# A change to a kernel

A Trainium2 kernel in raw Bass. Each change is traced through the code before it is run; then its result is given, and at the end why.

## The inputs

From the reference program:

~~~python
D_MODEL = 1024
BATCH = 1
SEQ = 512
DEPTH = 2
CHUNK = 64
N_MIXERS = 2
N_CONV_LAYERS = (DEPTH + 1) // 2
N_SSD_LAYERS = DEPTH // 2
N_MOD = 6
EPS = 1e-6
SC_WIDTH = 3
M_EXPAND = 2
M_D_INNER = M_EXPAND * D_MODEL
M_HEAD_DIM = 64
M_N_HEADS = M_D_INNER // M_HEAD_DIM
M_N_GROUPS = 8
M_HEADS_PER_GROUP = M_N_HEADS // M_N_GROUPS
M_D_STATE = 128
M_CONV_WIDTH = 4
M_CONV_DIM = M_D_INNER + 2 * M_N_GROUPS * M_D_STATE
M_IN_DIM = M_D_INNER + M_CONV_DIM + M_N_HEADS
SSD_CHUNK = CHUNK
D_FF = -(-8 * D_MODEL // (3 * 256)) * 256
DEPTH_2 = 1
HEAD_DIM = 64
A_HEADS = 8
A_KV_HEADS = 2
A_WINDOW = 128
B_HEADS = 8
B_KV_GROUPS = 2
CMP_BLOCK = 32
CMP_STRIDE = 16
CMP_HIDDEN = 256
SLC_BLOCK = 64
SLC_TOPK = 16
NSA_WINDOW = 512
NUM_BUCKETS = 32
MAX_DISTANCE = 128
D_FF_2 = 2816
CONV_WIDTH = 3
Q_BLOCK = 128
NEG = -1e30
BIG = 1e30
A_Q_DIM = A_HEADS * HEAD_DIM
A_KV_DIM = A_KV_HEADS * HEAD_DIM
B_Q_DIM = B_HEADS * HEAD_DIM
B_KV_DIM = B_KV_GROUPS * HEAD_DIM
def setup_inputs(seed=0):
    out = dict(first_inputs(seed))
    for name, value in second_inputs(seed + 1).items():
        if name != "x":
            out[name + "_2"] = value
    return out
def setup_inputs(seed=0):
    import zlib
    import numpy as np
    out = dict(_drawn_inputs(seed))
    spreads = {}
    factors = {'m_conv_b': 7.031,
     'm_d': 3.149,
     'm_norm_g': 8.0,
     'norm_mix_2': 8.0,
     'attn_sinks_2': 64.0,
     'cmp_pos_k_2': 8.0,
     'cmp_pos_v_2': 11.042,
     'norm_ffn_2': 4.268,
     'conv_b_2': 8.0}
    for name, (base, spread) in spreads.items():
        noise = np.random.default_rng([zlib.crc32(name.encode()), seed]).standard_normal(out[name].shape)
        drawn = base * np.exp(spread * noise) if base else spread * noise
        out[name] = __import__('jax').numpy.asarray(drawn.astype(out[name].dtype))
    for name, factor in factors.items():
        out[name] = (out[name] * factor).astype(out[name].dtype)
    return out
~~~

## The kernel

This version passes the check below. Parts that the changes do not touch are left out, as marked.

~~~python
from contextlib import ExitStack
import numpy as np
import concourse.bass as bass
from concourse import mybir
F32 = mybir.dt.float32
F32R = mybir.dt.float32r
ACT = mybir.ActivationFunctionType
ALU = mybir.AluOpType
AX = mybir.AxisListType
P = 128
S = 512
NT = S // P
D = 1024
KD = D // P
# ... lines 15 to 17 left out
RING = 4
CH = 8
NEG = -1e30
GROUPS = 8
HPG = 4
HEADS = GROUPS * HPG
GSTEP = 6
PACK = 1280
OFF_COL = {0: (512, 384), 2: (896, 128), 1: (1024, 256)}
CMP, STRIDE = 32, 16
NCMP = (S - CMP) // STRIDE + 1
WB = 1024
TB = 896
WA = 384
TA = 256
BUCKETS = 32
CHUNKS = dict(a_in=24, a_out=8, f_in0=44, f_out0=32, m_in=1 + GROUPS * GSTEP, m_out=16,
              f_in1=44, f_out1=32, w_in=33 + 8, up=8, w_out=8, g_in=44, g_out=32)
TILES = dict(a_in=24, a_out=8, f_in0=44, f_out0=8, m_in=1 + GROUPS * GSTEP, m_out=8,
             f_in1=44, f_out1=8, w_in=33, up=16, w_out=8, g_in=44, g_out=8)
INS = dict(a_in=8, a_out=8, f_in0=8, f_out0=22, m_in=8, m_out=16, f_in1=8, f_out1=22, w_in=8,
           up=8, w_out=8, g_in=8, g_out=22)
def starts(sizes):
    at, out = 0, {}
# ... lines 42 to 50 left out
C0, NCH = starts(CHUNKS)
T0, _ = starts(TILES)
I0, _ = starts(INS)
VCOLS = dict(c=8, ada_b=96, norm_g=64, a_conv=24, m_conv=128, m_conv_b=32, m_norm=16, m_d=16,
             pos_k=16, pos_v=16, norm_mix=8, norm_ffn=8, norm_final=8, g_conv=132, g_conv_b=44)
V0, NV = starts(VCOLS)
# ... lines 57 to 62 left out
def program(nc, io):
    with ExitStack() as ctx:
        def sem(name):
            return ctx.enter_context(nc.semaphore(name))
        def sb(name, shape, dt=F32):
            return ctx.enter_context(nc.sbuf_tensor(name, shape, dt))
# ... lines 69 to 72 left out
        vec = sb("vec", [P, NV])
        kst = sb("kst", [P, NK])
        ones = sb("ones", [P, P])
        mod = sb("mod", [P, 96])
        csil = sb("csil", [P, KD])
        ncol = sb("ncol", [P, 4, 2, KD])
        zcol = sb("zcol", [P, 1])
# ... lines 80 to 90 stand in the diff
        def V(name, j):
            if isinstance(j, int):
                return vec[:, V0[name] + j:V0[name] + j + 1]
            return vec[:, bass.ds(V0[name] + j, 1)]
        def view(at, name, shape, dt=F32):
            with ExitStack() as v:
                if at:
                    v.enter_context(nc.sbuf_tensor(f"pad_{name}", [P, at // 4], F32))
                return v.enter_context(nc.sbuf_tensor(name, shape, dt))
        KB = 1024
        H = 0
        G = 32 * KB
        h_hi = view(H, "h_hi", [P, KD, S], F32R)
        h_lo = view(H + 16 * KB, "h_lo", [P, KD, S], F32R)
# ... lines 105 to 113 stand in the diff
        cg = view(G + 12 * KB, "cg", [P, 2, S])
        zg = view(G + 16 * KB, "zg", [P, 2, 2, S])
        csb = view(G + 24 * KB, "csb", [P, 2, PACK])
        eb = view(G + 34 * KB, "eb", [P, 2, PACK])
        cbm = view(G + 76 * KB, "cbm", [P, PACK])
# ... lines 119 to 133 left out
        qst = view(G + 83 * KB, "qst", [P, 2, S])
        gates = view(G + 87 * KB, "gates", [P, NT, 24])
        sinkb = view(G + 87 * KB + 384, "sinkb", [P, 8])
        stat = view(G + 87 * KB + 448, "stat", [P, 4, 8, NT])
        blk = view(G + 64 * KB, "blk", [P, 16, 2, NCMP])
# ... lines 139 to 147 stand in the diff
        raw_in = [sem(f"raw_in{s}") for s in range(RING)]
# ... lines 149 to 159 stand in the diff
        y_scaled = sem("y_scaled")
        gate_out, prod_out = sem("gate_out"), sem("prod_out")
        dt_lin, dt_exp, a_exp, cs_ready, cs_out, tokT_done, tok_ready = (
            sem(n) for n in ("dt_lin", "dt_exp", "a_exp", "cs_ready", "cs_out", "tokT_done", "tok_ready"))
        grp_ready, xT_done, xdt_done, cb_done, cbm_dve, cbm_act = (
            sem(n) for n in ("grp_ready", "xT_done", "xdt_done", "cb_done", "cbm_dve", "cbm_act"))
        csb_in = [sem("csb_in0"), sem("csb_in1")]
        seg_done, exp_done, m_done, y_done, y_evac, yt_done, gsq_out, gacc, gsum, gstd, y32_out = (
            sem(n) for n in ("seg_done", "exp_done", "m_done", "y_done", "y_evac", "yt_done", "gsq_out", "gacc",
                             "gsum", "gstd", "y32_out"))
        vt_done, v_out = sem("vt_done"), sem("v_out")
        tbl_in, hot_sum, brow_out, brow_wr, rows_wr, sink_in, w2_in = (
            sem(n) for n in ("tbl_in", "hot_sum", "brow_out", "brow_wr", "rows_wr", "sink_in", "w2_in"))
        bias_in = [sem("bias_in0"), sem("bias_in1")]
        kc_in, blk_out, blk_split, blk_ready, hid_out, cmp_sum, cmp_out = (
            sem(n) for n in ("kc_in", "blk_out", "blk_split", "blk_ready", "hid_out", "cmp_sum", "cmp_out"))
        q_st, score_done, soft_done, pexp_done, pn_done, tr_done, pt_done, pv_done = (
            sem(n) for n in ("q_st", "score_done", "soft_done", "pexp_done", "pn_done", "tr_done", "pt_done", "pv_done"))
        block = ctx.enter_context(nc.Block())
        def tile(t, j):
# ... lines 180 to 185 stand in the diff
            return (tb[:, 0, :], tb[:, 1, :], ta[:, 0, :], ta[:, 1, :])[i]
        def prob_buf(u):
            return (ta[:, 0, :], ta[:, 1, :], sq[:, 0, :], sq[:, 1, :])[u % 4]
        def turn(c, it, n):
            return c // RING + it * (n // RING)
        class Chain:
            def __init__(self, eng, steps):
                self.eng, self.steps, self.v, self.it, self.per = eng, steps, 0, 0, 0
            def loop(self, it, per):
                self.it, self.per, self.base = it, per, self.v
# ... lines 196 to 200 left out
                self.v += 1
                ins.then_inc(self.steps, 1)
                return self.v
            def wait(self, v):
# ... lines 205 to 211 stand in the diff
                s = c % RING
                if c >= RING:
                    sp.wait_ge(lo_ready, c - RING + 1 + it * n)
                dst = raw[:, s].rearrange("p k m -> p (k m)")[:, 0:cols]
                sp.dma_start(dst, src).then_inc(raw_in[s], 16)
            def at(w, i):
# ... lines 218 to 244 stand in the diff
                if j >= 6:
                    sp.wait_ge(brow_wr, 16)
                    for hh in range(8 * (j - 6), 8 * (j - 5)):
                        n0, w = (0, WB) if hh >= 8 else (WB, WA)
                        dst = io["rows"][hh, 0:P * (w + 1)].rearrange("(p w) -> p w", p=P)[:, 0:w]
                        sp.dma_start(dst, io["brow"][hh:hh + 1, n0:n0 + w].broadcast_to([P, w])).then_inc(rows_wr, 16)
            def uniform(name):
                n = CHUNKS[name]
                with sp.Fori(0, n // RING) as it:
                    for u in range(RING):
                        load(at(io[name], it * RING + u), C0[name] + u, it, RING)
                for u in range(n - n % RING, n):
                    load(io[name][u], C0[name] + u)
            def pairs(name):
                with sp.Fori(0, 2) as it:
                    for m in range(4):
                        for u in range(4):
# ... lines 262 to 287 stand in the diff
            chunks(0, 0, 40, CHUNKS["f_in0"])
            pairs("f_out0")
            def mixer_weights(i, it=0, n=0):
                load(at(io["m"], i + it * n), C0["m_in"] + i, it, n)
            def decay_row(r, h, first=False):
                if not first:
                    sp.wait_ge(exp_done, h - 1)
                src = io["cs"][h:h + 1, :] if isinstance(h, int) else io["cs"][bass.ds(h, 1), :]
                sp.dma_start(csb[:, r % 2, :], src.broadcast_to([P, PACK])).then_inc(csb_in[r % 2], 16)
# ... lines 297 to 306 left out
            sp.wait_ge(cs_ready, 1)
# ... lines 308 to 336 left out
        def _(pool):
# ... lines 338 to 347 left out
        def _(pe):
            PRODUCTS = ((whi, "hi"), (whi, "lo"), (wlo, "hi"))
            def chunk(c, it, n, bank, ktiles, k0, xs, first, last, wait_in=None):
                s = c % RING
                pe.wait_ge(lo_ready, c + 1 + it * n)
                for kk in range(ktiles):
                    k = k0 + kk
                    if wait_in is not None:
                        pe.wait_ge(in_ready, wait_in + k + 1)
                    for i, (w, part) in enumerate(PRODUCTS):
                        mm = nc.tensor.matmul(psum[bank][:], w[:, s, kk, :], xs[part == "lo"][:, k, :],
                                              start=first and kk == 0 and i == 0,
                                              stop=last and kk == ktiles - 1 and i == 2)
                mm.then_inc(chunk_done, 1)
            def bank_of(t, it=0, n=0):
                b = t % 4
                if t >= 4:
                    pe.wait_ge(bank_free[b], t // 4 + it * (n // 4))
                return b
# ... lines 367 to 372 stand in the diff
                for k in range(KD):
                    pe.wait_ge(in_ready, I0[name] + k + 1)
                    for i in range(2):
                        for j, (w, part) in enumerate(PRODUCTS):
                            mm = nc.tensor.matmul(psum[banks[i]][:], w[:, (C0[name] + u + i) % RING, k, :],
                                                  (h_hi, h_lo)[part == "lo"][:, k, :],
                                                  start=k == 0 and j == 0, stop=k == KD - 1 and j == 2)
                        if k == KD - 1:
                            mm.then_inc(chunk_done, 1)
# ... lines 382 to 388 left out
            def column_sums(n):
                pe.wait_ge(acc_done, KD * (n + 1))
                nc.tensor.matmul(psum[4][:], ones[:], acc[:], start=True, stop=True).then_inc(sum_done, 1)
            def x_sums(n):
# ... lines 393 to 417 stand in the diff
                    else:
                        pe.wait_ge(brow_out, j)
# ... lines 420 to 434 stand in the diff
                if n == 0:
                    with pe.Fori(0, 4) as it:
                        two("f_in0", 0, it, 8)
# ... lines 438 to 445 stand in the diff
                else:
                    with pe.Fori(0, 11) as it:
                        two("f_in1", 0, it, 4)
                        for u in range(2, 4):
                            single("f_in1", u, it, 4, wait=False)
# ... lines 451 to 456 left out
            def ssd_sum(g):
                pe.wait_ge(gacc, g + 1)
                nc.tensor.matmul(psum[6][:], ones[:], sq[:, 0, :], start=True, stop=True).then_inc(gsum, 1)
            def ssd_turn(g, p):
                pe.wait_ge(grp_ready, 4 * (g + 1))
                for f in range(2):
                    for i in range(NT):
                        mm = nc.tensor.transpose(psum[4 + f][:, i * P:(i + 1) * P], xg[:, p, f, i * P:(i + 1) * P], ident)
                mm.then_inc(xT_done, 1)
            def ssd_cb(g, p):
# ... lines 467 to 470 left out
                for i, b, col in ((0, 5, 0), (2, 5, 384), (1, 6, 0)):
                    n = OFF_COL[i][1]
                    mm = nc.tensor.matmul(psum[b][:, col:col + n], bg[:, p, i * P:(i + 1) * P], cg[:, p, (i + 1) * P:S],
                                          start=True, stop=True)
                mm.then_inc(cb_done, 1)
            def ssd_y(g, r, h):
# ... lines 477 to 479 left out
                for i in range(NT):
                    w = xdt[:, i, r // 2, 64 * (r % 2):64 * (r % 2) + 64]
                    mm = nc.tensor.matmul(bank[rows, i * P:(i + 1) * P], w, eb[:, r % 2, i * P:(i + 1) * P],
                                          start=i == 0, stop=i == NT - 1, skip_group_check=True)
                    if i in OFF_COL:
                        at, n = OFF_COL[i]
                        mm = nc.tensor.matmul(bank[rows, (i + 1) * P:S], w, eb[:, r % 2, at:at + n],
# ... lines 487 to 513 left out
            for i in range(NT):
                nc.tensor.transpose(psum[4][:, i * HEADS:(i + 1) * HEADS], cs[:, i * P:(i + 1) * P], ident[0:HEADS, 0:HEADS])
                mm = nc.tensor.transpose(psum[5][:, i * HEADS:(i + 1) * HEADS], dts[:, 6, i * P:(i + 1) * P], ident[0:HEADS, 0:HEADS])
# ... lines 517 to 536 left out
            def compress(i):
                kv, m, half = i // 4, i // 2 % 2, i % 2
# ... lines 539 to 579 left out
            with pe.Fori(0, 4) as r:
# ... lines 581 to 599 left out
                def turn_probs(u):
# ... lines 601 to 606 left out
                    if kind == "C":
                        for i in range(NT):
                            mm = nc.tensor.transpose(bank[0:NCMP, i * P:(i + 1) * P], sp_[:, i * 32:i * 32 + NCMP], ident)
                    else:
                        k0, k1 = span(kind, qt)
                        for i in range((k1 - k0) // P):
                            mm = nc.tensor.transpose(bank[:, i * P:(i + 1) * P], sp_[:, i * P:(i + 1) * P], ident)
                    mm.then_inc(tr_done, 1)
                def values(u):
# ... lines 616 to 620 left out
                    if kind == "C":
                        mm = nc.tensor.matmul(bank[rows, :], vcmp[0:NCMP, 64 * e:64 * e + 64], pt[0:NCMP, :],
                                              start=True, stop=False, skip_group_check=True)
                    else:
                        k0, k1 = span(kind, qt)
                        for i in range((k1 - k0) // P):
                            mm = nc.tensor.matmul(bank[rows, qt * P:(qt + 1) * P],
# ... lines 628 to 640 left out
            for u in range(8):
                c = C0["up"] + u
                for half in range(2):
# ... lines 644 to 648 left out
                    for kk in range(4):
                        k = 4 * half + kk
                        pe.wait_ge(in_ready, I0["up"] + 8)
                        for i, (w, part) in enumerate(PRODUCTS):
                            mm = nc.tensor.matmul(psum[b][:], w[:, c % RING, k, :], (h_hi, h_lo)[part == "lo"][:, k, :],
# ... lines 654 to 667 left out
        def _(act):
            def split_hi(c, it=0, n=0):
# ... lines 670 to 673 left out
                if c >= RING:
                    act.wait_ge(chunk_done, c - RING + 1 + it * n)
                nc.scalar.activation(whi[:, s], raw[:, s], ACT.Copy).then_inc(hi_ready, 1)
            def done(c, it=0, n=0):
                act.wait_ge(chunk_done, c + 1 + it * n)
            def read_out(t, it=0, n=0):
                act.wait_ge(bank_free[t % 4], t // 4 + 1 + it * (n // 4))
            def root(n):
                if n in X_SUMS:
                    act.wait_ge(acc_done, KD * (n + 1))
                else:
                    act.wait_ge(sum_done, n + 1 - sum(i < n for i in X_SUMS))
                nc.scalar.activation(rstd[:], psum[4][:], ACT.Sqrt, bias=epscol[:], scale=1.0 / D).then_inc(std_out, 1)
# ... lines 687 to 690 left out
            def x_squares(n, r):
                for k in range(KD):
                    act.wait_ge(x_done, KD * r + k + 1)
# ... lines 694 to 699 stand in the diff
                    nc.scalar.activation(tb[:, k % 2, :], ta[:, k % 2, :], ACT.Identity, bias=b(k), scale=a(k))
                    nc.scalar.activation(h_hi[:, k, :], ta[:, k % 2, :], ACT.Identity, bias=b(k), scale=a(k)).then_inc(in_hi, 1)
            def mod_norm(i, phase, q):
                norm_out(i, phase, lambda k: ncol[:, q, 0, k:k + 1], lambda k: mod[:, 3 * q * KD + k:3 * q * KD + k + 1])
            def plain_norm(i, phase, name):
                norm_out(i, phase, lambda k: V(name, k), lambda k: zcol[:])
            def y_tile(name, n, m, chunks, it=0):
                c = C0[name] + m * chunks
                for u in range(chunks - 1):
                    split_hi(c + RING + u, it, 4 * chunks)
                done(c + chunks - 1, it, 4 * chunks)
                b = (T0[name] + m) % 4
# ... lines 712 to 720 stand in the diff
                square(x[:, k, :], 0, k)
# ... lines 722 to 728 stand in the diff
                done(c)
                nc.scalar.activation(ta[:, j % 2, :], psum[t % 4][:], ACT.Copy).then_inc(bank_free[t % 4], 1)
                if 1 <= j <= 3:
                    act.wait_ge(hot_sum, j)
                    e = min(S * j, WB + WA)
                    nc.scalar.activation(brow[:, S * (j - 1):e], psum[6][0:16, 0:e - S * (j - 1)], ACT.Copy).then_inc(brow_out, 1)
# ... lines 735 to 737 left out
                nc.scalar.activation(g_hi[:, j, :], tb[:, j % 2, :], ACT.Copy).then_inc(in_hi, 1)
            with act.Fori(0, 2) as it:
                for m in range(4):
                    y_tile("a_out", 1, m, 1, it)
# ... lines 742 to 748 stand in the diff
                with act.Fori(0, 11) as it:
                    for u in range(0, 4, 2):
                        c, t, j = C0[f_in] + u, T0[f_in] + u, u // 2
                        done(c, it, 4)
                        nc.scalar.activation(ta[:, j, :], psum[t % 4][:], ACT.Silu).then_inc(bank_free[t % 4], 1)
# ... lines 754 to 756 left out
                        nc.scalar.activation(tile(g_hi, it * 2 + j), tb[:, j, :], ACT.Copy).then_inc(in_hi, 1)
                with act.Fori(0, 2) as it:
                    for m in range(4):
                        y_tile(f_out, 3 + 4 * n, m, 4, it)
                root(3 + 4 * n)
# ... lines 762 to 769 stand in the diff
            def conv_silu(G, s, it, n):
                t = T0["m_in"] + 1 + GSTEP * G + s
                read_out(t, it, n * GSTEP)
                dst = (xg[:, G % 2, 0], xg[:, G % 2, 1], bg[:, G % 2], cg[:, G % 2])[s]
# ... lines 774 to 776 left out
                nc.scalar.activation(dst, tb[:, s % 2, :], ACT.Silu, bias=bias).then_inc(grp_ready, 1)
# ... lines 778 to 785 left out
            def ssd_exp(h, r):
                act.wait_ge(csb_in[r % 2], 16 * (h // 2 + 1) if isinstance(h, int) else 16 * (h[0] // 2 + 1) + h[1] * (8 * h[2]))
# ... lines 788 to 973 left out
        def _(dve):
            TT, TS, STT = nc.vector.tensor_tensor, nc.vector.tensor_scalar, nc.vector.scalar_tensor_tensor
# ... lines 976 to 980 left out
            def lo_part(dst, whole, hi, i):
                dve.wait_ge(in_hi, i + 1)
                TT(dst, whole, hi.bitcast(F32), ALU.subtract).then_inc(in_ready, 1)
            def clear_acc():
                step(nc.vector.memset(acc[:], 0.0))
            def add_square(n, k, it=0, per=0):
                dve.wait_ge(sq_out, KD * n + k + 1 + it * per)
                if KD * n + k:
                    dve.wait_ge(acc_done, KD * n + k + it * per)
                TT(acc[:], acc[:], sq[:, k % 2, :], ALU.add).then_inc(acc_done, 1)
            def reciprocal(n):
                dve.wait_ge(std_out, n + 1)
                step(nc.vector.reciprocal(rstd[:], rstd[:]))
            def residual(r, n):
                reciprocal(n - 1)
                for k in range(KD + 1):
                    if k < KD:
                        if k >= 2:
                            dve.wait_ge(x_done, KD * r + k - 1)
                        TT(ta[:, k % 2, :], y[:, k, :], rstd[:], ALU.mult).then_inc(y_scaled, 1)
                    if k >= 1:
                        dve.wait_ge(y_scaled, KD * r + k)
                        STT(out=x[:, k - 1, :], in0=ta[:, (k - 1) % 2, :], scalar=ncol[:, r, 1, k - 1:k], in1=x[:, k - 1, :],
                            op0=ALU.mult, op1=ALU.add).then_inc(x_done, 1)
            def norm_in(i, n, phase):
                reciprocal(n)
                for k in range(KD + 1):
                    if k < KD:
                        if k >= 2:
                            dve.wait_ge(in_hi, I0[phase] + k - 1)
# ... lines 1011 to 1033 stand in the diff
                STT(out=ncol[:, q, 0, :], in0=mod[:, s:s + KD], scalar=1.0, in1=vec[:, g:g + KD],
                    op0=ALU.add, op1=ALU.mult).then_inc(ncol_ready, 1)
            def gate_col(q):
                s = (3 * q + 2) * KD
                g = V0["norm_g"] + (2 * q + 1) * KD
                step(TT(ncol[:, q, 1, :], mod[:, s:s + KD], vec[:, g:g + KD], ALU.mult))
            def taps(out, src, name, j, width, free=None, wait=True):
# ... lines 1041 to 1043 left out
                for d in range(1, width):
                    ins = STT(out=out[:, d:S], in0=src[:, 0:S - d], scalar=col(width - 1 - d), in1=out[:, d:S],
                              op0=ALU.mult, op1=ALU.add)
                    if d < width - 1 or free is None:
                        step(ins)
                if free is not None:
# ... lines 1050 to 1076 stand in the diff
                done(C0["a_in"] + 3 * j + 1)
                ins = TT(ta[:, j % 2, :], ta[:, j % 2, :], psum[(t + 1) % 4][:], ALU.mult)
                ins.then_inc(bank_free[(t + 1) % 4], 1)
                dve.wait_ge(bank_free[(t + 1) % 4], (t + 1) // 4 + 1)
                taps(tb[:, j % 2, :], ta[:, j % 2, :], "a_conv", j, 3)
# ... lines 1082 to 1096 stand in the diff
            norm_in(1, 2, "f_in0")
            def ffn(n):
                f_in, f_out = f"f_in{n}", f"f_out{n}"
                def hidden(j, it, n):
                    c, t = C0[f_in] + 2 * j, T0[f_in] + 2 * j
                    read_out(t, it, 2 * n)
                    done(c + 1, it, 2 * n)
                    b = (t + 1) % 4
                    TT(tb[:, j % 2, :], ta[:, j % 2, :], psum[b][:], ALU.mult).then_inc(bank_free[b], 1)
# ... lines 1106 to 1121 stand in the diff
                        gate_col(q)
                    with dve.Fori(0, 3) as it:
                        for j in range(16, 18):
                            hidden(j, it, 2)
# ... lines 1126 to 1130 left out
                with dve.Fori(0, 2) as it:
                    for m in range(4):
                        add_square(3 + 4 * n, m, it, 4)
                residual(1 + 2 * n, 4 + 4 * n)
            dve.wait_ge(brow_wr, 16)
            dve.wait_ge(hot_sum, 3)
# ... lines 1137 to 1142 stand in the diff
            STT(out=dts[:, X, :], in0=dts[:, SUM, :], scalar=-1.0, in1=dts[:, SUM, :], op0=ALU.mult, op1=ALU.min).then_inc(dt_lin, 1)
            TS(dts[:, MAX, :], dts[:, SUM, :], 0.0, None, ALU.max).then_inc(bank_free[b], 1)
            dve.wait_ge(dt_exp, 1)
            step(TS(dts[:, SERIES, :], dts[:, EXP, :], 2.0, None, ALU.add))
            step(nc.vector.reciprocal(dts[:, SERIES, :], dts[:, SERIES, :]))
# ... lines 1148 to 1154 left out
            dve.wait_ge(a_exp, 1)
            step(TS(dts[:, X, :], dts[:, DT, :], dtp[:, 2:3], -1.0, ALU.mult, ALU.mult))
            step(nc.vector.memset(dts[:, EXP, :], 1.0))
            for i in range(NT):
                at = slice(i * P, (i + 1) * P)
# ... lines 1160 to 1426 left out
def layout(a):
    ins = {}
# ... lines 1429 to 1436 left out
    vecs["m_conv_b"] = by_group(a["m_conv_b"][0].reshape(4 * GROUPS, P), 4).T
    ins["vec"] = np.concatenate([vecs[n] for n in VCOLS], axis=1)
    qvalid = np.ones((P, NT))
    qvalid[:CMP - 1, 0] = 0
# ... lines 1441 to 1448 stand in the diff
    for i in range(2):
        ins[f"f_in{i}"] = interleave(*(stationary(w) for w in np.split(a["f_w_in"][i], 2, axis=1)))
        ins[f"f_out{i}"] = halves(stationary(a["f_w_out"][i]))
# ... lines 1452 to 1458 left out
    at = dict(zip("qa ka va qb kc vc ks vs kw vw gn ga gb".split(),
                  np.cumsum([0, 512, 128, 128, 512, 128, 128, 128, 128, 128, 128, 24, 1024])))
    part = lambda n, width=P: w[:, at[n]:at[n] + width]
# ... lines 1462 to 1467 left out
    order = {w_chunk(u): t for u, t in enumerate(ins["w_in"])} | {cmp_chunk(i): t for i, t in enumerate(cmp)}
# ... lines 1469 to 1480 left out
def kernel(**arrays):
    import concourse.bacc as bacc
    from concourse.bass_utils import run_bass_kernel_spmd
    ins = layout({n: np.asarray(v) for n, v in arrays.items()})
    nc = bacc.Bacc("TRN2", target_bir_lowering=False, num_devices=1)
    io = {n: nc.dram_tensor(n + "_d", v.shape, F32, kind="ExternalInput").ap() for n, v in ins.items()}
    io["out"] = nc.dram_tensor("out_d", [KD, P, S], F32, kind="ExternalOutput").ap()
    io["cs"] = nc.dram_tensor("cs_d", [HEADS, PACK], F32, kind="Internal").ap()
    io["brow"] = nc.dram_tensor("brow_d", [16, WB + WA], F32, kind="Internal").ap()
    io["rows"] = nc.dram_tensor("rows_d", [16, P * (WB + 1)], F32, kind="Internal").ap()
# ... lines 1491 to 1494 left out
~~~

## The check

Each version is built for the chip and then run in the instruction-level simulator with its race detector on. The run must end, and the outputs must be finite and agree with the reference within bounds. A version can fail by a data race, a semaphore race, a deadlock, NaN or inf, wrong values, a read of memory that it has not written, or a refusal by the build. The simulator fills memory that was never written with NaN and refuses most reads of bytes that still belong to an earlier tile. The race detector takes semaphore waits and drains, with what follows from them, as order. Queue order serves between TensorE's matmuls and transposes, except in the row-tile case below; on another engine it does not order a compute instruction's write after an earlier compute instruction's read, whatever the distance. It also counts as data races, when nothing orders them, two engines on one PSUM bank and 32-partition quadrant, reads included; two matmuls from different row tiles of one tiling mode into one bank and quadrant; and two Pool instructions in which different Q7 cores both read or both write the same 16 partitions, the cores being counted from each operand's start partition. A wait on an engine's compute instruction covers its earlier compute instructions. Most reads of SBUF or PSUM bytes last written under another tensor's name are refused, padding included.

## Change 1, to the kernel above

~~~diff
--- before.py
+++ after.py
@@ -80,11 +80,11 @@
         epscol = sb("epscol", [P, 1])
         dtp = sb("dtp", [HEADS, 4])
         acc = sb("acc", [P, S])
+        modacc = sb("modacc", [P, S])
         sq = sb("sq", [P, 2, S])
         rstd = sb("rstd", [P, S])
         ta = sb("ta", [P, 2, S])
         tb = sb("tb", [P, 2, S])
-        modacc = sb("modacc", [P, 2, 256])
         ident = kst[:, K0["ident"]:K0["ident"] + P]
         tri = kst[:, K0["tri"]:K0["tri"] + P]
         qvalid = kst[:, K0["qvalid"]:K0["qvalid"] + NT]
@@ -105,9 +105,9 @@
         g_hi = view(G, "g_hi", [P, KF, S], F32R)
         g_lo = view(G + 44 * KB, "g_lo", [P, KF, S], F32R)
         y = view(H, "y", [P, KD, S])
-        ada_a = [view(at, f"ada_a{i}", [P, KD, 256]) for i, at in enumerate((G + 16 * KB, G + 24 * KB))]
-        ada_first = [view(at, f"ada_first{i}", [P, 2, KD, 256]) for i, at in enumerate((H, H + 16 * KB, G, G + 16 * KB))]
-        ada_f = [view(at, f"ada_f{i}", [P, KD, 256]) for i, at in enumerate((G + 36 * KB, G + 80 * KB))]
+        ada_a = [view(at, f"ada_a{i}", [P, KD // 2, S]) for i, at in enumerate((G + 16 * KB, G + 24 * KB))]
+        ada_first = [view(G + 16 * KB * i, f"ada_first{i}", [P, KD, S]) for i in range(4)]
+        ada_f = [view(at, f"ada_f{i}", [P, KD // 2, S]) for i, at in enumerate((G + 36 * KB, G + 80 * KB))]
         y32 = view(G + 44 * KB, "y32", [P, 16, S])
         xg = view(G, "xg", [P, 2, 2, S])
         bg = view(G + 8 * KB, "bg", [P, 2, S])
@@ -139,9 +139,9 @@
         blk_hi = view(G + 68 * KB, "blk_hi", [P, 16, 2, NCMP], F32R)
         blk_lo = view(G + 83 * KB, "blk_lo", [P, 16, 2, NCMP], F32R)
         w2 = rstd[:, 0:256].rearrange("p (a m d) -> p a m d", a=2, m=2)
-        hot = view(G + 62 * KB, "hot", [BUCKETS + 1, WB + WA])
-        brow = view(G + 68 * KB, "brow", [16, WB + WA])
-        tbl = view(G + 74 * KB, "tbl", [BUCKETS + 1, 16])
+        hot = view(G + 66 * KB, "hot", [BUCKETS + 1, WB + WA])
+        brow = view(G + 72 * KB, "brow", [16, WB + WA])
+        tbl = view(G + 78 * KB, "tbl", [BUCKETS + 1, 16])
         mg_hi = view(G + 32 * KB, "mg_hi", [P, KD, S], F32R)
         mg_lo = view(G + 48 * KB, "mg_lo", [P, KD, S], F32R)
         psum = [ctx.enter_context(nc.psum_tensor(f"bank{b}", [P, S], F32)) for b in range(8)]
@@ -149,11 +149,12 @@
         hi_ready, lo_ready, chunk_done = sem("hi_ready"), sem("lo_ready"), sem("chunk_done")
         bank_free = [sem(f"bank_free{b}") for b in range(4)]
         in_hi, in_ready = sem("in_hi"), sem("in_ready")
-        x_in, vec_in, const_ready, csil_ready, out_ready, out_done = (
-            sem(n) for n in ("x_in", "vec_in", "const_ready", "csil_ready", "out_ready", "out_done"))
-        first_in = [sem(f"first_in{p}") for p in range(4)]
+        x_in, vec_in, kst_in, const_ready, csil_ready, out_ready, out_done = (
+            sem(n) for n in ("x_in", "vec_in", "kst_in", "const_ready", "csil_ready", "out_ready", "out_done"))
+        first_in = [[sem(f"first_in{p}_{h}") for h in range(2)] for p in range(4)]
         ada_in = [sem("ada_in0"), sem("ada_in1")]
-        mod_part, mod_sum, mod_out, ncol_ready = (sem(n) for n in ("mod_part", "mod_sum", "mod_out", "ncol_ready"))
+        ada_half, mod_part, mod_sum, mod_out, ncol_ready = (
+            sem(n) for n in ("ada_half", "mod_part", "mod_sum", "mod_out", "ncol_ready"))
         sq_out, acc_done, sum_done, std_out, x_done, t_out = (
             sem(n) for n in ("sq_out", "acc_done", "sum_done", "std_out", "x_done", "t_out"))
         dve_step = sem("dve_step")
@@ -180,6 +181,8 @@
             if isinstance(j, int):
                 return t[:, j, :]
             return t[:, bass.ds(j, 1), :].rearrange("p a n -> p (a n)")
+        def first_bank(p):
+            return psum[(5, 6, 7, 4)[p]]
         def score_bank(u):
             return psum[(0, 1, 4, 7)[u % 4]]
         def stage(i):
@@ -205,7 +208,7 @@
                 self.eng.wait_ge(self.steps, v + self.it * self.per)
             def __call__(self, ins):
                 self.wait(self.note(ins))
-        X_SUMS = (2, 4, 6, 8)
+        X_SUMS = (0, 2, 4, 6, 8)
         @block.sync
         def _(sp):
             def load(src, c, it=0, n=0, cols=CH * P):
@@ -218,27 +221,36 @@
                 if isinstance(i, int):
                     return w[i]
                 return w[bass.ds(i, 1)].rearrange("a p n -> (a p) n")
-            def ada(ring, v, i):
-                sp.wait_ge(mod_part, i - 1)
-                sp.dma_start(ring[v % 2].rearrange("p k n -> p (k n)"), at(io["ada"], i)).then_inc(ada_in[v % 2], 16)
+            def ada(ring, d, it=0, n=0):
+                for h in range(2):
+                    if h or d == 4:
+                        sp.wait_ge(mod_part, d + it * n)
+                    else:
+                        sp.wait_ge(ada_half, d - 4 + it * n)
+                    sp.dma_start(ring[h].rearrange("p k n -> p (k n)"), at(io["ada"], 2 * d + h + it * (2 * n))).then_inc(ada_in[h], 16)
+            def ada_start(p):
+                for h in range(2):
+                    dst = ada_first[p][:, 4 * h:4 * h + 4].rearrange("p k n -> p (k n)")
+                    sp.dma_start(dst, io["ada"][2 * p + h]).then_inc(first_in[p][h], 16)
             sp.dma_start(vec[:], io["vec"]).then_inc(vec_in, 16)
+            ada_start(0)
             sp.dma_start(x[:], io["x"].rearrange("p (k n) -> p k n", k=KD)).then_inc(x_in, 16)
-            sp.dma_start(kst[:], io["kst"]).then_inc(vec_in, 16)
-            sp.dma_start(dtp[:, 0:2], io["dtp"]).then_inc(vec_in, 16)
+            ada_start(1)
+            for v in range(4):
+                load(io["a_in"][v], v)
+            ada_start(2)
+            ada_start(3)
             sp.dma_start(tbl[:], io["tbl"]).then_inc(tbl_in, 16)
             sp.dma_start(hot[:], io["hot"]).then_inc(tbl_in, 16)
-            for v in range(8):
-                sp.dma_start(ada_first[v // 2][:, v % 2].rearrange("p k n -> p (k n)"), io["ada"][v]).then_inc(first_in[v // 2], 16)
-                if v < 4:
-                    load(io["a_in"][v], v)
+            sp.dma_start(kst[:], io["kst"]).then_inc(kst_in, 16)
+            sp.dma_start(dtp[:, 0:2], io["dtp"]).then_inc(kst_in, 16)
             for j in range(8):
                 for s in range(3):
                     c = 3 * j + s
                     if c >= 4:
                         load(io["a_in"][c], c)
                 if j:
-                    for u in range(2):
-                        ada(ada_a, u, 6 + 2 * j + u)
+                    ada(ada_a, 3 + j)
                 if j == 5:
                     sp.wait_ge(brow_out, 3)
                     sp.dma_start(io["brow"], brow[:]).then_inc(brow_wr, 16)
@@ -262,26 +274,24 @@
                             w = at(io[name], it * 8 + 2 * m + u // 2)
                             lo, hi = ((0, 6 * P), (6 * P, 11 * P))[u % 2]
                             load(w[:, lo:hi], C0[name] + 4 * m + u, it, 16, hi - lo)
-            uniform("a_out")
-            for u in range(2):
-                ada(ada_a, u, 22 + u)
+            for u in range(CHUNKS["a_out"]):
+                load(io["a_out"][u], C0["a_out"] + u)
+                if u == 2:
+                    ada(ada_a, 11)
             def chunks(it, n, first, last):
                 for u in range(first, last):
                     load(at(io["f_in0"], it * n + u), C0["f_in0"] + u, it, n)
-            def pair(v, it=0, n=0):
-                for u in range(2):
-                    ada(ada_f, v + u, it * n + (v + u))
             def turn_of(it, first, last):
                 chunks(it, 8, first, first + 3)
-                pair(26 + 6 * (first // 8 - 1), it, 6)
+                ada(ada_f, 13 + 3 * (first // 8 - 1), it, 3)
                 chunks(it, 8, first + 3, first + 5)
-                pair(28 + 6 * (first // 8 - 1), it, 6)
+                ada(ada_f, 14 + 3 * (first // 8 - 1), it, 3)
                 chunks(it, 8, first + 5, first + 7)
                 if not last:
-                    pair(30 + 6 * (first // 8 - 1), it, 6)
+                    ada(ada_f, 15 + 3 * (first // 8 - 1), it, 3)
                 chunks(it, 8, first + 7, first + 8)
             chunks(0, 0, 0, 8)
-            pair(24)
+            ada(ada_f, 12)
             with sp.Fori(0, 3) as it:
                 turn_of(it, 8, False)
             turn_of(0, 32, True)
@@ -367,6 +377,19 @@
             def single(name, u, it=0, n=0, xs=(h_hi, h_lo), wait=True, c=None):
                 b = bank_of(T0[name] + u, it, n)
                 chunk(C0[name] + (u if c is None else c), it, n, b, CH, 0, xs, True, True, I0[name] if wait else None)
+            def four(name):
+                pe.wait_ge(lo_ready, C0[name] + 4)
+                for k in range(KD):
+                    pe.wait_ge(in_ready, I0[name] + k + 1)
+                    for i in range(4):
+                        for j, (w, part) in enumerate(PRODUCTS):
+                            mm = nc.tensor.matmul(psum[i][:], w[:, (C0[name] + i) % RING, k, :],
+                                                  (h_hi, h_lo)[part == "lo"][:, k, :],
+                                                  start=k == 0 and j == 0, stop=k == KD - 1 and j == 2)
+                        if k == KD - 1:
+                            mm.then_inc(chunk_done, 1)
+                    if k in (1, 3):
+                        first_sum(2 + k // 2)
             def two(name, u, it=0, n=0):
                 banks = [bank_of(T0[name] + u + i, it, n) for i in range(2)]
                 pe.wait_ge(lo_ready, C0[name] + u + 2 + it * n)
@@ -393,25 +416,26 @@
                 for k in range(KD):
                     pe.wait_ge(sq_out, KD * n + k + 1)
                     nc.tensor.matmul(psum[4][:], ones[:], sq[:, k % 2, :], start=k == 0, stop=k == KD - 1).then_inc(acc_done, 1)
-            def modulation(v, i):
+            def modulation(i):
                 pe.wait_ge(mod_part, i + 1)
-                for b in range(2):
-                    mm = nc.tensor.matmul(psum[5 + 2 * (v % 2)][:, b:b + 1], modacc[:, v % 2, b * P:(b + 1) * P],
+                for b in range(4):
+                    mm = nc.tensor.matmul(psum[5][:, b:b + 1], modacc[:, b * P:(b + 1) * P], ones[:, 0:1], start=True, stop=True)
+                mm.then_inc(mod_sum, 1)
+            def first_sum(p):
+                pe.wait_ge(mod_part, p + 1)
+                for b in range(4):
+                    mm = nc.tensor.matmul(first_bank(p)[:, b:b + 1], (modacc, acc)[p % 2][:, b * P:(b + 1) * P],
                                           ones[:, 0:1], start=True, stop=True)
                 mm.then_inc(mod_sum, 1)
             pe.wait_ge(const_ready, 1)
-            column_sums(0)
-            for p in range(4):
-                pe.wait_ge(mod_part, 2 * (p + 1))
-                for b in range(4):
-                    mm = nc.tensor.matmul(psum[5][:, 4 * p + b:4 * p + b + 1], stage(p)[:, b * P:(b + 1) * P], ones[:, 0:1],
-                                          start=True, stop=True)
-                mm.then_inc(mod_sum, 2)
+            first_sum(0)
+            x_sums(0)
+            first_sum(1)
+            four("a_in")
             for j in range(8):
-                if j == 0:
-                    two("a_in", 0)
-                for s in range(0 if j else 2, 3):
-                    single("a_in", 3 * j + s)
+                for s in range(3):
+                    if 3 * j + s >= 4:
+                        single("a_in", 3 * j + s)
                 if j < 3:
                     if j == 0:
                         pe.wait_ge(tbl_in, 32)
@@ -420,15 +444,13 @@
                     e = min(S, WB + WA - S * j)
                     nc.tensor.matmul(psum[6][0:16, 0:e], tbl[:], hot[:, S * j:S * j + e], start=True, stop=True).then_inc(hot_sum, 1)
                 if 1 <= j < 7:
-                    for u in range(2):
-                        modulation(u, 6 + 2 * j + u)
+                    modulation(3 + j)
             for u in range(KD):
                 single("a_out", u, xs=(g_hi, g_lo))
                 if u == 1:
-                    for v in range(20, 22):
-                        modulation(v, v)
-            for v in range(22, 24):
-                modulation(v, v)
+                    modulation(10)
+                if u == 6:
+                    modulation(11)
             column_sums(1)
             x_sums(2)
             def ffn(n):
@@ -438,8 +460,7 @@
                         for u in range(2, 8):
                             single("f_in0", u, it, 8, wait=False)
                             if u in (3, 5, 7):
-                                for v in range(24 + u - 3, 24 + u - 1):
-                                    modulation(v, it * 6 + v)
+                                modulation(it * 3 + (12 + (u - 3) // 2))
                     with pe.Fori(0, 3) as it:
                         for u in range(4):
                             single("f_in0", 32 + u, it, 4, wait=False)
@@ -694,6 +715,8 @@
                     square(x[:, k, :], n, k)
             def norm_out(i, phase, a, b):
                 for k in range(KD):
+                    if i == 0:
+                        act.wait_ge(ncol_ready, k // 2 + 1)
                     act.wait_ge(t_out, KD * i + k + 1)
                     if k >= 2:
                         act.wait_ge(in_ready, I0[phase] + k - 1)
@@ -712,9 +735,8 @@
                 square(psum[b][:], n, m, it, 4)
                 nc.scalar.activation(tile(y, it * 4 + m), psum[b][:], ACT.Copy).then_inc(bank_free[b], 1)
                 split_hi(c + RING + chunks - 1, it, 4 * chunks)
-            act.wait_ge(vec_in, 48)
+            act.wait_ge(vec_in, 16)
             nc.scalar.activation(csil[:], vec[:, V0["c"]:V0["c"] + KD], ACT.Silu).then_inc(csil_ready, 1)
-            nc.scalar.activation(dtp[:, 2:3], dtp[:, 1:2], ACT.Exp).then_inc(a_exp, 1)
             act.wait_ge(x_in, 16)
             act.wait_ge(const_ready, 1)
             for k in range(KD):
@@ -722,7 +744,6 @@
             root(0)
             for c in range(RING):
                 split_hi(c)
-            act.wait_ge(ncol_ready, 1)
             mod_norm(0, "a_in", 0)
             for j in range(8):
                 c, t = C0["a_in"] + 3 * j, T0["a_in"] + 3 * j
@@ -742,7 +763,7 @@
             root(1)
             x_squares(2, 0)
             root(2)
-            act.wait_ge(ncol_ready, 2)
+            act.wait_ge(ncol_ready, 5)
             mod_norm(1, "f_in0", 1)
             def ffn(n):
                 f_in, f_out = f"f_in{n}", f"f_out{n}"
@@ -762,8 +783,10 @@
                 x_squares(4 + 4 * n, 1 + 2 * n)
                 root(4 + 4 * n)
             ffn(0)
-            act.wait_ge(ncol_ready, 4)
+            act.wait_ge(ncol_ready, 7)
             mod_norm(2, "m_in", 2)
+            act.wait_ge(kst_in, 32)
+            nc.scalar.activation(dtp[:, 2:3], dtp[:, 1:2], ACT.Exp).then_inc(a_exp, 1)
             act.wait_ge(dt_lin, 1)
             nc.scalar.activation(dts[:, 1, :], dts[:, 0, :], ACT.Exp).then_inc(dt_exp, 1)
             split_hi(C0["m_in"] + RING)
@@ -1011,23 +1034,52 @@
                         TT(ta[:, k % 2, :], x[:, k, :], rstd[:], ALU.mult).then_inc(t_out, 1)
                     if k >= 1:
                         lo_part(h_lo[:, k - 1, :], tb[:, (k - 1) % 2, :], h_hi[:, k - 1, :], I0[phase] + k - 1)
-            def mod_evac(v, it=0):
-                i = v + it * 6
+            def mod_evac(d, it=0):
+                i = d + it * 3
                 dve.wait_ge(mod_sum, i + 1)
-                dst, b = ((mod[:, 2 * v:2 * v + 2], vec[:, V0["ada_b"] + 2 * v:V0["ada_b"] + 2 * v + 2]) if isinstance(it, int)
-                          else (mod[:, bass.ds(i * 2, 2)], vec[:, bass.ds(i * 2 + V0["ada_b"], 2)]))
-                TT(dst, psum[5 + 2 * (v % 2)][:, 0:2], b, ALU.add).then_inc(mod_out, 1)
-            def mod_unit(v, ring, it=0):
-                if v >= 10:
-                    mod_evac(v - 2, it)
-                dve.wait_ge(ada_in[v % 2], 16 * (v // 2 - 3) + it * (16 * 3))
-                out = modacc[:, v % 2, :]
-                step(TS(out, ring[v % 2][:, 0, :], csil[:, 0:1], None, ALU.mult))
-                for k in range(1, KD):
-                    ins = STT(out=out, in0=ring[v % 2][:, k, :], scalar=csil[:, k:k + 1], in1=out, op0=ALU.mult, op1=ALU.add)
+                dst, b = ((mod[:, 4 * d:4 * d + 4], vec[:, V0["ada_b"] + 4 * d:V0["ada_b"] + 4 * d + 4]) if isinstance(it, int)
+                          else (mod[:, bass.ds(i * 4, 4)], vec[:, bass.ds(i * 4 + V0["ada_b"], 4)]))
+                TT(dst, psum[5][:, 0:4], b, ALU.add).then_inc(mod_out, 1)
+            def mod_unit(d, ring, it=0):
+                if d >= 5:
+                    mod_evac(d - 1, it)
+                out, half = modacc[:], KD // 2
+                dve.wait_ge(ada_in[0], 16 * (d - 3) + it * (16 * 3))
+                step(TS(out, ring[0][:, 0, :], csil[:, 0:1], None, ALU.mult))
+                for k in range(1, half):
+                    ins = STT(out=out, in0=ring[0][:, k, :], scalar=csil[:, k:k + 1], in1=out, op0=ALU.mult, op1=ALU.add)
+                    if k < half - 1:
+                        step(ins)
+                ins.then_inc(ada_half, 1)
+                dve.wait_ge(ada_half, d - 3 + it * 3)
+                dve.wait_ge(ada_in[1], 16 * (d - 3) + it * (16 * 3))
+                for k in range(half, KD):
+                    ins = STT(out=out, in0=ring[1][:, k - half, :], scalar=csil[:, k:k + 1], in1=out, op0=ALU.mult, op1=ALU.add)
                     if k < KD - 1:
                         step(ins)
                 ins.then_inc(mod_part, 1)
+            def first_part(p, h):
+                out, half = (modacc, acc)[p % 2][:], KD // 2
+                dve.wait_ge(first_in[p][h], 16)
+                if h == 0:
+                    if p >= 2:
+                        dve.wait_ge(mod_sum, p - 1)
+                    step(TS(out, ada_first[p][:, 0, :], csil[:, 0:1], None, ALU.mult))
+                for k in range(max(1, half * h), half * (h + 1)):
+                    ins = STT(out=out, in0=ada_first[p][:, k, :], scalar=csil[:, k:k + 1], in1=out, op0=ALU.mult, op1=ALU.add)
+                    if k < KD - 1:
+                        step(ins)
+                if h:
+                    ins.then_inc(mod_part, 1)
+            def first_cols(p):
+                by_kind = lambda t: t.rearrange("p (a k) -> p a k", a=2)
+                dve.wait_ge(mod_sum, p + 1)
+                TT(by_kind(mod[:, 0:16])[:, :, 2 * p:2 * p + 2], by_kind(first_bank(p)[:, 0:4]),
+                   by_kind(vec[:, V0["ada_b"]:V0["ada_b"] + 16])[:, :, 2 * p:2 * p + 2], ALU.add).then_inc(mod_out, 1)
+                dve.wait_ge(mod_out, p + 1)
+                s, g = KD + 2 * p, V0["norm_g"] + 2 * p
+                STT(out=ncol[:, 0, 0, 2 * p:2 * p + 2], in0=mod[:, s:s + 2], scalar=1.0, in1=vec[:, g:g + 2],
+                    op0=ALU.add, op1=ALU.mult).then_inc(ncol_ready, 1)
             def scale_col(q):
                 s = (3 * q + 1) * KD
                 g = V0["norm_g"] + 2 * q * KD
@@ -1050,27 +1102,25 @@
                     ins.then_inc(free, 1)
             nc.vector.memset(zcol[:], 0.0)
             nc.vector.memset(epscol[:], EPS)
-            nc.vector.memset(acc[:], 0.0)
             nc.vector.memset(ones[:], 1.0).then_inc(const_ready, 1)
-            dve.wait_ge(const_ready, 1)
-            for k in range(KD):
-                add_square(0, k)
             dve.wait_ge(csil_ready, 1)
-            dve.wait_ge(vec_in, 48)
+            dve.wait_ge(vec_in, 16)
+            for p in range(2):
+                for h in range(2):
+                    first_part(p, h)
+            reciprocal(0)
             for p in range(4):
-                dve.wait_ge(first_in[p], 32)
-                out = stage(p).rearrange("p (a n) -> p a n", a=2)
-                step(TS(out, ada_first[p][:, :, 0, :], csil[:, 0:1], None, ALU.mult))
-                for k in range(1, KD):
-                    ins = STT(out=out, in0=ada_first[p][:, :, k, :], scalar=csil[:, k:k + 1], in1=out, op0=ALU.mult, op1=ALU.add)
-                    if k < KD - 1:
-                        step(ins)
-                ins.then_inc(mod_part, 2)
-            dve.wait_ge(mod_sum, 8)
-            TT(mod[:, 0:16], psum[5][:, 0:16], vec[:, V0["ada_b"]:V0["ada_b"] + 16], ALU.add).then_inc(mod_out, 8)
-            dve.wait_ge(mod_out, 8)
-            scale_col(0)
-            norm_in(0, 0, "a_in")
+                first_cols(p)
+                for k in range(2 * p, 2 * p + 2):
+                    if k >= 2:
+                        dve.wait_ge(in_hi, I0["a_in"] + k - 1)
+                    TT(ta[:, k % 2, :], x[:, k, :], rstd[:], ALU.mult).then_inc(t_out, 1)
+                if p < 2:
+                    first_part(p + 2, 0)
+                for k in range(2 * p, 2 * p + 2):
+                    lo_part(h_lo[:, k, :], tb[:, k % 2, :], h_hi[:, k, :], I0["a_in"] + k)
+                if p < 2:
+                    first_part(p + 2, 1)
             for j in range(8):
                 t = T0["a_in"] + 3 * j
                 read_out(t)
@@ -1082,15 +1132,12 @@
                 done(C0["a_in"] + 3 * j + 2)
                 TT(tb[:, j % 2, :], tb[:, j % 2, :], psum[(t + 2) % 4][:], ALU.mult).then_inc(bank_free[(t + 2) % 4], 1)
                 lo_part(g_lo[:, j, :], tb[:, j % 2, :], g_hi[:, j, :], I0["a_out"] + j)
-                for u in range(2):
-                    mod_unit(8 + 2 * j + u, ada_a)
+                mod_unit(4 + j, ada_a)
             clear_acc()
             with dve.Fori(0, 2) as it:
                 for m in range(4):
                     add_square(1, m, it, 4)
-            mod_evac(22)
-            mod_evac(23)
-            dve.wait_ge(mod_out, 24)
+            dve.wait_ge(mod_out, 11)
             gate_col(0)
             scale_col(1)
             residual(0, 2)
@@ -1106,16 +1153,14 @@
                     lo_part(tile(g_lo, it * n + j), tb[:, j % 2, :], tile(g_hi, it * n + j), it * n + (I0[f_out] + j))
                 if n == 0:
                     with dve.Fori(0, 4) as it:
-                        step.loop(it, 6 * (KD - 1))
+                        step.loop(it, 3 * (KD - 2))
                         for j in range(4):
                             hidden(j, it, 4)
                             if j < 3:
-                                for v in range(24 + 2 * j, 26 + 2 * j):
-                                    mod_unit(v, ada_f, it)
+                                mod_unit(12 + j, ada_f, it)
                         step.end(4)
-                    mod_evac(46)
-                    mod_evac(47)
-                    dve.wait_ge(mod_out, 50)
+                    mod_evac(23)
+                    dve.wait_ge(mod_out, 24)
                     gate_col(1)
                     for q in range(2, 4):
                         scale_col(q)
@@ -1137,6 +1182,7 @@
             ffn(0)
             norm_in(2, 4, "m_in")
             done(C0["m_in"])
+            dve.wait_ge(kst_in, 32)
             b = T0["m_in"] % 4
             X, EXP, SERIES, SQUARE, SUM, MAX, DT = range(7)
             step(TS(dts[:, SUM, :], psum[b][0:HEADS, :], dtp[:, 0:1], None, ALU.add))
@@ -1441,8 +1487,9 @@
     ins["kst"] = np.concatenate([np.eye(P), np.triu(np.ones((P, P))), qvalid], axis=1).astype(np.float32)
     ins["dtp"] = np.stack([a["m_dt_bias"][0], a["m_a_log"][0]], axis=1)
     ins["x"] = moving(a["x"][0].T)
-    ada = a["ada_w"]
-    ins["ada"] = ada.reshape(KD, P, 48, 256).transpose(2, 1, 0, 3).reshape(48, P, KD * 256)
+    order = [c for p in range(4) for c in (2 * p, 2 * p + 1, 8 + 2 * p, 9 + 2 * p)] + list(range(16, 96))
+    ada = a["ada_w"].reshape(2, KD // 2, P, 96, P)[:, :, :, order]
+    ins["ada"] = ada.reshape(2, KD // 2, P, 24, S).transpose(3, 0, 2, 1, 4).reshape(48, P, KD // 2 * S)
     b, c, v = (stationary(w) for w in np.split(a["a_w_in"][0], 3, axis=1))
     ins["a_in"] = interleave(c, v, b)
     ins["a_out"] = stationary(a["a_w_out"][0])
~~~

### Trace

1. Hunks in order.
 - modacc becomes [P,S], still 2 KiB.
 - ada_first becomes four 16 KiB views at G+0/16/32/48 KiB. ada_a and ada_f become 8 KiB halves.
 - hot, brow and tbl move to G+66/72/78 KiB.
 - Semaphores kst_in, ada_half and eight first_in are declared; first_bank is (5,6,7,4).
 - X_SUMS gains 0.
 - SP: ada loads two halves per unit d, start loads are reordered, a_out is unrolled with unit 11 inside, and the f_in0 units are renumbered.
 - PE: four(), one-bank modulation, first_sum and x_sums(0).
 - ACT: per-pair ncol_ready waits, and the dtp Exp moves later.
 - DVE: mod_unit in halves, first_part/first_cols, and counts 11, 24 and KD-2.
 - Host: the ada column order.

2. Overlap in G. ada_first covers G+0..64 KiB. hot takes 5632 B (66..71.5), brow 72..77.5, and tbl 64 B at 78. These are disjoint, and ada_f[1] starts at 80. During a_in, g_hi tiles 0..7 use 0..16 and g_lo tiles use 44..60. In f_in0, g_lo tile 11 onward covers hot and brow. Is that ordered? The DVE lines `dve.wait_ge(brow_wr, 16)` and `dve.wait_ge(hot_sum, 3)` stand before ffn(0), covering the DMA read of brow and the PE reads of hot and tbl.

3. Overwriting ada_first. ada d=4 writes G+16..32, over ada_first[1]. Both halves wait `mod_part` 4, reached after first_part(3,1). g_lo[0] and g_lo[1] cover the end of ada_first[2] and are written by DVE itself, where queue order does not serve. first_cols(3) waits mod_sum 4, and PE reached that only after mod_part 4, so the earlier reads are covered. ACT's g_hi[0] follows chunk_done, which follows in_ready 8.

4. Start, by hand. DVE runs first_part(0) into modacc and first_part(1) into acc; the TS writes each before any read, so dropping acc's memset harms nothing. PE: first_sum(0) waits mod_part 1, then x_sums(0) waits sq_out 1..8, then first_sum(1) waits mod_part 2. ACT squares x, root(0) waits acc_done 8 and increments std_out, and DVE's reciprocal(0) passes. x is read by DVE without its own x_in wait; ACT waited x_in before std_out, so it is ordered. sum_done counts: root(1) waits 2-1 = 1, root(3) waits 4-2 = 2; both match with column_sums(0) gone.

5. Can PE and DVE lock in four()?
 - p=0: mod_sum 1, t_out 1 and 2, first_part(2,0) after mod_sum 1, lo_part 0 and 1, first_part(2,1) gives mod_part 3.
 - PE does k=0,1 on in_ready 1,2, then first_sum(2) gives mod_sum 3.
 - p=1: first_cols(1) on mod_sum 2, then k=2,3, and first_part(3) gives mod_part 4. PE's first_sum(3) follows k=3.
 - p=2 needs mod_sum 3 and p=3 needs 4; both are supplied before PE asks for in_ready 5.
 ACT waits ncol_ready k//2+1, and the p-th STT precedes its t_out. No cycle.

6. Banks. first_sum(3) writes bank 4, which root(0) reads on ACT. It waits mod_part 4, later on DVE than reciprocal(0)'s std_out wait; ordered. Bank 6 is read by first_cols(1) and rewritten by the hot matmul, after in_ready 8; ordered. modulation(4) rewrites bank 5 after mod_part 5, after first_cols(0). In general modulation(i) waits mod_part i+1, and unit i began with mod_evac(i-1). That evac waits mod_sum i, which also protects modacc. The open f32r groups sit in banks 0..3, each with its own start, so first_sum's start flags clear no bits there; the Trainium skill's PSUM page limits the clear to the written bank.

7. four() and slots. It needs lo_ready 4; ACT splits chunks 0..3 before mod_norm. Later chunks satisfy 3j+s>=4, so each of 0..23 is computed once, and chunk_done rises by one per bank at k=7, in chunk order.

8. ada ring counts. Unit d leaves ada_half at d-3 and mod_part at d+1. Half 0 of d waits ada_half d-4 and half 1 waits mod_part d, both exactly the previous unit's consumption. For d=5 that is 1 and 5. The ada_in wait is 16*(d-3): 16 at d=4, 144 at d=12, 192 at d=15. Only one load per semaphore is in flight, so the DMA page's shared-semaphore hazard does not arise.

9. Loop units. SP issues 12, then 13..21 over three trips, then 22 and 23. DVE takes 12..14 plus 3*it, ending at 23. PE takes the same numbers at u=3,5,7. Steps per unit: one TS, k=1,2, then k=4,5,6, which is 6 = KD-2, times 3 units per trip. The omitted half-boundary step is replaced by the ada_half wait d-3+3*it.

10. a_out and unit 11. SP issues it after chunk 26, on mod_part 11 (DVE j=6). Does DVE j=6 need chunk 27? ACT's splits by then appear to reach 24, already loaded; the ACT split lines are omitted. Unit 11 needs mod_sum 11 from PE at u=1, whose in_ready 8 of a_out precedes unit 11 on DVE. PE u=6 may need a bank that ACT frees after add_square, hence after unit 11, but unit 11 asks nothing of PE beyond u=1. Closed.

11. mod_out: 4 from first_cols plus evacs 4..10 gives 11, covering columns 0..43. gate_col(0) reads 16..23, ACT's norm 1 reads 24..31, scale_col(1) reads 32..39. At the end 4+20 = 24. gate_col(1) reads 40..47 after that. ncol_ready: 4, 5, then 7 with q=2,3; ACT's waits are 5 and 7.

12. Host order. Unit p holds blocks 2p, 2p+1, 8+2p, 9+2p; first_cols scatters them with a=2 into mod columns 2p.. and 8+2p... From 16 the order is plain, matching mod[:,4d:4d+4]. The transpose (3,0,2,1,4) gives row 2d+h with k = 4h+kk, as the DVE halves use.

13. kst and dtp. vec_in is waited at 16 for vec alone. DVE waits kst_in 32 before dtp[:,0:1], ACT before the Exp, and a_exp still precedes the dtp[:,2:3] read. PE's ident uses follow grp_ready or DVE's cs work; Pool's lines are omitted and nothing printed shows an earlier use there.

14. Operands: DVE's first_cols has one PSUM and one SBUF tensor, all starting in partition 0. Semaphore growth is small.

15. Every count resolved. The riskiest new access is first_sum(3) writing bank 4 inside four(), after ACT's root(0) read of that bank; mod_part 4 behind reciprocal(0)'s std_out wait closes it. The forecast is a pass, with residual risk in omitted lines.

Verdict before the run: it passes the check (chance of passing: 85 in 100).

### Result

The version passed the check. It also gave the right result on a Trainium2 chip.

## Why change 1 passed

A near version failed with a data race:

~~~text
PsumBankConflict: PSUM bank conflict (core 0): DVE READ(bank5) and the earlier PE WRITE(bank5) both use PSUM bank 5, partitions 0-31, and nothing orders them: the earlier instruction is PE instruction #16 and engine DVE is only synchronized with PE instructions through #12.
Prior Instruction I-1435 :  PE Matmult out=[dt.float32@bank5_set+7:[[512, 128], [1, 1]]] in=[dt.float32@ones_set:[[128, 128], [1, 1]], dt.float32@acc_set+384:[[512, 128], [1, 128]]] start_tensor_calc=True stop_tensor_calc=True tile_size=(128, 128) tile_position=(0, 0)  update:S[mod_sum]++1
[cut]
~~~

From that version to this one:

~~~diff
--- before.py
+++ after.py
@@ -182,4 +182,6 @@
                 return t[:, j, :]
             return t[:, bass.ds(j, 1), :].rearrange("p a n -> p (a n)")
+        def first_bank(p):
+            return psum[(5, 6, 7, 4)[p]]
         def score_bank(u):
             return psum[(0, 1, 4, 7)[u % 4]]
@@ -423,5 +425,5 @@
                 pe.wait_ge(mod_part, p + 1)
                 for b in range(4):
-                    mm = nc.tensor.matmul(psum[5][:, 4 * p + b:4 * p + b + 1], (modacc, acc)[p % 2][:, b * P:(b + 1) * P],
+                    mm = nc.tensor.matmul(first_bank(p)[:, b:b + 1], (modacc, acc)[p % 2][:, b * P:(b + 1) * P],
                                           ones[:, 0:1], start=True, stop=True)
                 mm.then_inc(mod_sum, 1)
@@ -1073,5 +1075,5 @@
                 by_kind = lambda t: t.rearrange("p (a k) -> p a k", a=2)
                 dve.wait_ge(mod_sum, p + 1)
-                TT(by_kind(mod[:, 0:16])[:, :, 2 * p:2 * p + 2], by_kind(psum[5][:, 4 * p:4 * p + 4]),
+                TT(by_kind(mod[:, 0:16])[:, :, 2 * p:2 * p + 2], by_kind(first_bank(p)[:, 0:4]),
                    by_kind(vec[:, V0["ada_b"]:V0["ada_b"] + 16])[:, :, 2 * p:2 * p + 2], ALU.add).then_inc(mod_out, 1)
                 dve.wait_ge(mod_out, p + 1)
~~~

The place most easily broken is DVE's `first_cols(0)` reading its PSUM sum while PE already runs `first_sum(1)`. `first_cols(p)` waits only `mod_sum` p+1, and `first_sum(1)` needs only `mod_part` 2, which DVE gives before `reciprocal(0)`. Nothing orders that read against the next sum. What keeps it right is `return psum[(5, 6, 7, 4)[p]]`: sum 0 is read in bank 5 while sum 1 is written in bank 6.

The near version put every sum in bank 5, at columns `4 * p + b`. The message names the write: `bank5_set+7` from `acc_set+384` is p=1, b=3. Instruction #16 is 4 (`first_sum(0)`) + 8 (`x_sums(0)`) + 4. "Only synchronized through #12" fits DVE's `std_out` wait, which reaches the last x_sums matmul. The DVE reader is not named; likely `first_cols(0)`.

The deciding rule, from the message and the Trainium skill's PSUM page, is that two engines may not touch one bank and quadrant unordered, even at disjoint columns. The old kernel also summed in bank 5, but `dve.wait_ge(mod_sum, 8)` put its single read after all four sums. Reuse is ordered too: `modulation(4)` waits `mod_part` 5 for bank 5, the hot matmul follows `in_ready` 8 for bank 6, and `first_sum(3)` waits `mod_part` 4 for bank 4.

The trace in hindsight. Step 6 came nearest to deciding it: it closes the later reuse of banks 4, 5 and 6. Yet it never sets `first_cols(0)` against `first_sum(1)`, the pair behind the near version's failure; the tuple appears only as a fact in step 1. Step 15 named bank 4 as the riskiest access, where the near run shows adjacent sums to be the exposed place. The counts recompute: `mod_out` 4+7=11 and 4+20=24, six steps per unit, `ada_in` 144 at d=12. Steps 10 and 13 rested partly on left-out ACT split and Pool lines; the pass settles both doubts for the simulator, and the chip run gave a right result.

To carry over. When one late read of several PE sums is split into a read per sum, check whether PE may already write the next sum into the same PSUM bank and quadrant, because disjoint columns do not separate the two engines.
